# A change to a kernel

A Trainium2 kernel in raw Bass. Each change is traced through the code before it is run; then its result is given, and at the end why.

## The inputs

From the reference program:

~~~python
D_MODEL = 1024
BATCH = 1
SEQ = 1024
DEPTH = 2
SSM_HEADS = 16
SSM_HEAD_DIM = 64
SSM_INNER = SSM_HEADS * SSM_HEAD_DIM
SSM_GROUPS = 2
SSM_STATE = 128
SSM_CONV = 5
SSM_CHUNK = 128
SSM_XBC = SSM_INNER + 2 * SSM_GROUPS * SSM_STATE
POOL_WIDTH = D_MODEL
POOL_WINDOWS = (2, 4, 8, 16)
POOL_GROUP = POOL_WIDTH // len(POOL_WINDOWS)
EVEN_IN = SSM_INNER + SSM_XBC + 2 * SSM_HEADS + POOL_WIDTH
EVEN_MIX = SSM_INNER + POOL_WIDTH
ATT_HEADS = 8
ATT_HEAD_DIM = 64
ATT_BLOCK = 128
REL_BUCKETS = 32
REL_MAX_DIST = 128
FF = 2816
FF_CONV = 3
EPS = 1e-6
N_EVEN = (DEPTH + 1) // 2
N_ODD = DEPTH // 2
kernel_name = 'hybrid_ssd_pool_diffattn_encoder'
~~~

The reference program's inputs, by name, type and shape:

~~~text
x: float32 [1, 1024, 1024]
c: float32 [1, 1024]
norm_g: float32 [2, 4, 1024]
w_ada: float32 [2, 1024, 6144]
b_ada: float32 [2, 6144]
e_w_in: float32 [1, 1024, 3616]
e_conv_w: float32 [1, 5, 1536]
e_conv_b: float32 [1, 1536]
e_dt_bias: float32 [1, 2, 16]
e_a_log: float32 [1, 2, 16]
e_d_skip: float32 [1, 16]
e_ssm_norm: float32 [1, 1024]
e_pool_w: float32 [1, 4, 256, 256]
e_pool_scale: float32 [1, 1024]
e_w_out: float32 [1, 2048, 1024]
o_w_qkv: float32 [1, 1024, 3072]
o_lam_q1: float32 [1, 64]
o_lam_k1: float32 [1, 64]
o_lam_q2: float32 [1, 64]
o_lam_k2: float32 [1, 64]
o_subln: float32 [1, 128]
o_w_o: float32 [1, 1024, 1024]
rel_table: float32 [32, 8]
f_w_up: float32 [2, 1024, 5632]
f_conv_w: float32 [2, 3, 2816]
f_conv_b: float32 [2, 2816]
f_w_down: float32 [2, 2816, 1024]
~~~

## The kernel

This version passes the check below. Parts that the changes do not touch are left out, as marked.

~~~python
from contextlib import ExitStack
import numpy as np
import concourse.bass as bass
from concourse import mybir
P = 128
SEQ = 1024
D = 1024
KT = D // P
CH = SEQ // P
HALF = 512
SSM_HEADS, SSM_HEAD_DIM, SSM_GROUPS, SSM_STATE = 16, 64, 2, 128
HPG = SSM_HEADS // SSM_GROUPS
SSM_XBC = 1024 + 2 * SSM_GROUPS * SSM_STATE
POOL_WINDOWS = (2, 4, 8, 16)
ATT_HEADS, ATT_DH = 8, 64
FF = 2816
EPS = 1e-6
LAM_INIT = 0.8 - 0.6 * float(np.exp(-0.3))
MASKED = -float(2 ** 100)
STRIP = 2048 - P
F32 = mybir.dt.float32
F32R = mybir.dt.float32r
ALU = mybir.AluOpType
ACT = mybir.ActivationFunctionType
ds = bass.ds
P_BADA, P_C, P_SSMN, P_PSC, P_SUBLN = 0, 96, 104, 112, 120
P_NG, P_CW = 0, 64
P_FCW, P_FCB, P_CB = 0, 66, 110
U_DT, U_U, U_XS, U_Z = 0, 1, 9, 21
U_OUTB, U_OUTA = 29, 37
# ... lines 31 to 37 stand in the diff
    with ctx:
        base = (nc.sbuf_base + 31) // 32 * 32
        KB = 1024
        def at(name, kb, shape, dt=F32):
            return nc.alloc_sbuf_tensor_at(name, shape, dt, offset=base + int(kb * KB))
        def sem(name):
            return ctx.enter_context(nc.semaphore(name))
        X = at("x_res", 0, [P, KT, SEQ])
        Hh = at("h_hi", 32, [P, KT, SEQ], F32R)
        Hl = at("h_lo", 64, [P, KT, SEQ], F32R)
        Hf = at("h_unnormed", 32, [P, KT, SEQ])
        w_raw = at("w_raw", 96, [P, 2, 1024])
        w_hi = at("w_hi", 104, [P, 2, 1024], F32R)
        w_lo = at("w_lo", 112, [P, 2, 1024], F32R)
        AR = 120
        w_f = at("w_first", AR, [P, 2, 1024])
        sq_sum = at("square_sum", AR + 36.25, [P, SEQ])
        sq = at("squares", AR + 40.5, [P, 2, SEQ])
        O = at("mix_out", AR + 49, [P, KT, SEQ])
        xin = at("x_in", AR, [P, CH, D])
        rows = at("param_rows", AR + 32, [P, 4, P])
# ... lines 59 to 64 stand in the diff
        CPW = 1028
        cp = at("conv_in", AR + 64, [P, 2, CPW])
        ca = at("conv_acc", AR + 72.25, [P, 2, SEQ])
        UPW = 1040
        up = at("pool_in", AR, [P, 2, UPW])
        ta = at("pool_a", AR + 8.25, [P, 2, UPW])
        tb = at("pool_b", AR + 16.5, [P, 2, UPW])
        pg = at("pool_g", AR + 25, [P, 2, SEQ])
        pool_w = at("pool_w", AR + 33, [P, 8, 256])
        edge = at("pool_edge", AR + 41, [P, 4, 16])
        dt_row = at("dt_rows", AR + 42, [P, SEQ])
        MS = AR + 82
        ident = at("ident", MS, [P, P])
        ones = at("ones", MS + 0.5, [P, P])
        par = at("params", MS + 1, [P, 4, P])
        mods = at("mods", MS + 3, [P, 96])
        coef = at("coef", MS + 3.375, [P, 8, 8])
        cs_c = at("silu_c", MS + 3.625, [P, 8])
        std = at("std", MS + 3.6875, [P, 8])
        rs = at("rstd", MS + 3.75, [P, 8])
        eps = at("eps", MS + 3.8125, [P, 8])
        lamv = at("lam_v", MS + 3.875, [P, 8])
        ada_r = [at("ada_part0", AR + 80.25, [P, 256]), at("ada_part1", MS + 4.25, [P, 256])]
        nlam = at("neg_lam", MS + 3.9375, [P, 8])
        NR = ADA_END - ADA_START
        pick = at("pick_row", MS + 5.25, [P, 2 * NR - 1])
        SHIFTS = ((0, 3), (1, 0), (1, 3))
        bhl = at("shift_split", MS + 5.5625, [P, len(SHIFTS), KT, 2], F32R)
        cv = at("shift_product", MS + 5.75, [P, 2, 2])
        c_in = at("shift_in_out", MS + 5.78125, [P, 2])
        pG = ctx.enter_context(nc.psum_tensor("psum_gemm", [P, 2, 1024], F32))
        pM = ctx.enter_context(nc.psum_tensor("psum_misc", [P, 2, 1024], F32))
        def scratch(name, shape):
            return nc.dram_tensor(name, shape, F32, kind="Internal").ap()
        z_dram = scratch("z_scratch", [KT, P, SEQ])
        yp_dram = scratch("yp_scratch", [KT, P, SEQ])
        acc_dram = scratch("acc_scratch", [KT, P, SEQ])
        o_dram = scratch("o_scratch", [ATT_HEADS, P, SEQ])
        dt_dram = scratch("dt_scratch", [32, SEQ])
        f_dram = scratch("bias_scratch", [ATT_HEADS, 2048])
        skew_dram = scratch("skew_scratch", [ATT_HEADS, P, STRIP])
        x_dram = scratch("x_scratch", [KT, P, SEQ])
        act_dram = scratch("ffn_act_scratch", [FF // P, P, SEQ])
        s_xsp = sem("x_moved")
        X_OUT, X_BACK = 32, 48
        s_loaded = [sem("w_loaded0"), sem("w_loaded1")]
        s_hi, s_lo, s_used = sem("w_hi_done"), sem("w_lo_done"), sem("w_used")
        s_par, s_xin = sem("params_then_resident_loaded2"), [sem("x_then_resident_loaded0"), sem("x_then_resident_loaded1")]
        s_atl, s_lam, s_f, s_fc, s_fs = (sem("att_tables_then_resident_loaded3"), sem("lambda_steps"), sem("bias_rows_done"),
                                                  sem("bias_rows_copied"), sem("bias_saved"))
        s_lexp = sem("lambda_exp")
        s_ident = sem("pool_constants_done")
        s_tap = sem("conv_first_tap")
        s_parT, s_parC = sem("params_transposed"), sem("params_copied")
        s_cs = sem("silu_c_done")
        s_xT, s_xC = sem("x_transposed"), sem("x_copied")
        s_adaF = [sem(f"ada_first_then_piece_loaded{n}") for n in range(4)]
# ... lines 122 to 127 stand in the diff
        s_t1, s_nh, s_nlV, s_nlP = sem("scaled"), sem("norm_hi_done"), sem("norm_lo_dve"), sem("norm_lo_pool")
        s_resV = sem("residual_added")
        s_hf, s_pair, s_wf = sem("unnormed_done"), sem("first_pair_step"), sem("w_first_loaded")
        s_raw = sem("unnormed_copied")
        s_small = sem("dve_steps_done")
        AT_FIRST, AT_KQ = (11, 23), 19
        s_pconst = sem("pool_const_then_ffn_act_saved")
        s_evin = [sem("inproj_evacuated0"), sem("inproj_evacuated1")]
        s_win, s_edge, s_pg = sem("window_then_t3_sum"), sem("edges_done"), sem("pool_g_done")
        s_ypm, s_ype = sem("yp_product"), sem("yp_evacuated")
        s_yps = [sem("yp_saved0"), sem("yp_saved1")]
        s_dts = sem("dt_saved")
        s_cch, s_conv, s_silu = sem("conv_step"), sem("conv_done"), sem("silu_done")
        s_zs = [sem("z_saved0"), sem("z_saved1")]
        s_init = sem("pads_zeroed")
        def unit_src(w, kt0, nk, c0, cw):
            return w.rearrange("(k p) n -> p k n", p=P)[:, ds(kt0, nk), ds(c0, cw)]
        def load_unit(sp, u0, i, src):
            s, nk = u0 % 2, src.shape[1]
            if u0 >= 2:
                sp.wait_ge(s_lo, u0 - 1 + 2 * i)
            sp.dma_start(w_raw[:, s, :].rearrange("p (k c) -> p k c", k=nk), src).then_inc(s_loaded[s], 16)
        def split_hi(act, u0, i=0):
            s = u0 % 2
            act.wait_ge(s_loaded[s], 16 * (u0 // 2 + 1) + 16 * i)
            if u0 >= 2:
                act.wait_ge(s_used, u0 - 1 + 2 * i)
            act.activation(w_hi[:, s], w_raw[:, s], ACT.Copy).then_inc(s_hi, 1)
        def split_lo(dve, u0, i=0):
            s = u0 % 2
            dve.wait_ge(s_hi, u0 + 1 + 2 * i)
            dve.tensor_tensor(w_lo[:, s], w_raw[:, s], w_hi[:, s].bitcast(F32), ALU.subtract).then_inc(s_lo, 1)
        def gemm_tile(pe, u0, ps, nk=KT, cw=P, m=0, rh=None, rl=None, k_wait=None, ks=None):
            s = u0 % 2
            for k in ks or range(nk):
                if k_wait:
                    k_wait(k)
                wh = w_hi[:, s, k * cw + m * P:k * cw + m * P + P]
                wl = w_lo[:, s, k * cw + m * P:k * cw + m * P + P]
                for n in range(2):
                    o, c = ps[:, n * HALF:(n + 1) * HALF], slice(n * HALF, (n + 1) * HALF)
                    pe.matmul(o, wh, rh[:, k, c], start=(k == 0), stop=False)
                    pe.matmul(o, wh, rl[:, k, c], start=False, stop=False)
                for n in range(2):
                    o, c = ps[:, n * HALF:(n + 1) * HALF], slice(n * HALF, (n + 1) * HALF)
                    last = pe.matmul(o, wl, rh[:, k, c], start=False, stop=(k == nk - 1))
            return last
        KIND = "xOOXOXOXO"
        add_p = [sum({"x": 0, "O": 0, "X": 0}[c] for c in KIND[:e]) for e in range(10)]
        add_v = [sum({"x": KT - 1, "O": KT - 1, "X": KT - 1}[c] for c in KIND[:e]) for e in range(10)]
        splits = [sum(KIND[f] in "xX" or f == 1 for f in range(e)) for e in range(10)]
        LO_POOL = 0
        def o_squares_act(act, e, ready):
# ... lines 181 to 197 left out
        def sums_pe(pe, tile, first=True, last=True):
            for c in range(CH):
                mm = pe.matmul(pM[:, 1, c:c + 1], tile[:, c * P:(c + 1) * P], ones[:, 0:1],
                               start=(first and c == 0), stop=last, skip_group_check=True)
# ... lines 202 to 210 left out
        def std_act(act, e):
            act.wait_ge(s_squ, e + 1)
            act.activation(std[:, 0:8], pM[:, 1, 0:8], ACT.Sqrt, bias=eps[:, 0:1], scale=1.0 / D).then_inc(s_std, 1)
# ... lines 214 to 223 left out
        def shift_pe(pe, e, u, x):
            s = (u + x) % 2
            pe.wait_ge(s_lo, u + x + 1)
            for w in (w_hi, w_lo):
                for k in range(KT):
                    mm = pe.matmul(pG[:, 0, 2 * x:2 * x + 2], w[:, s, k * P:(k + 1) * P],
                                   bhl[:, e // 2 - 1, k], start=(w is w_hi and k == 0), stop=(w is w_lo and k == KT - 1),
                                   skip_group_check=True)
            mm.then_inc(s_used, 1)
        def shift_act(act, u):
            act.wait_ge(s_used, u + 2)
            act.activation(cv[:].rearrange("p x b -> p (x b)"), pG[:, 0, 0:4], ACT.Copy)
# ... lines 236 to 266 left out
        def residual(who, eng, e, g, a=None, u=None):
# ... lines 268 to 284 left out
            elif who == "act":
                std_act(eng, e)
                if not last:
                    shift_act(eng, u)
                    for k in range(KT):
                        eng.wait_ge(s_resV, res_v(e, k))
                        eng.activation(Hf[:, k], X[:, k], ACT.Copy, scale=a(k)).then_inc(s_hf, 1)
# ... lines 292 to 306 left out
        def norm(who, eng, e, src, a, b, between=None, after_first=None):
# ... lines 308 to 319 left out
            if who == "pe":
# ... lines 321 to 323 left out
                if e == 0:
                    eng.wait_ge(s_fc, 4)
                    for _ in range(4):
                        eng.matmul(pG[:, 1, HALF:], X[:, 0, 0:P], X[:, 0, 0:HALF], start=True, stop=True)
            elif who == "act":
                std_act(eng, e)
                between(eng)
                for k in range(KT):
# ... lines 332 to 339 left out
                    else:
                        eng.activation(Hh[:, k], O[:, k], ACT.Copy).then_inc(s_nh, 1)
# ... lines 342 to 375 left out
        def ada_owner(b):
            if b < ADA_START:
                return s_adaV, ADA_DVE.index(b) + 1
            return s_adaV, len(ADA_DVE) + b - ADA_START + 1
        def ada_src(eng, b):
            if b >= ADA_END:
                ge(eng, s_late[b % 2], 16 * ((b - ADA_END) // 2 + 1))
                return ada_wl[:, b % 2]
            if b < ADA_START:
                eng.wait_ge(s_adaF[b // 2], 16)
                return ada_w0[:, b // 2, :, (b % 2) * 256:(b % 2) * 256 + 256]
            eng.wait_ge(s_adaL[b % 2], 16 * ((b - ADA_START) // 2 + 1))
            return ada_w[:, b % 2]
        def ada_part(b):
            if b < ADA_START:
                return ada_w0[:, b // 2, 0, (b % 2) * 256:(b % 2) * 256 + 256]
            return ada_wl[:, b % 2, 0] if b >= ADA_END else ada_r[b % 2][:]
        def ada_dve(dve, b):
            w = ada_src(dve, b)
            n = 7 * (ada_owner(b)[1] - 1)
            for k in range(KT):
                c = cs_c[:, k:k + 1]
                if k:
                    dve.wait_ge(s_avc, n + k)
                if k == KT - 1 and ADA_START + 2 <= b < ADA_END:
                    dve.wait_ge(s_red, b - 1)
                if k == 0:
                    dve.tensor_scalar(w[:, 0], w[:, 0], c, None, ALU.mult).then_inc(s_avc, 1)
                elif k < KT - 1:
                    dve.scalar_tensor_tensor(w[:, 0], w[:, k], c, w[:, 0], ALU.mult, ALU.add).then_inc(s_avc, 1)
                else:
                    dve.scalar_tensor_tensor(ada_part(b), w[:, k], c, w[:, 0], ALU.mult, ALU.add).then_inc(s_adaV, 1)
        def ada_pe(pe, b):
            pe.wait_ge(*ada_owner(b))
            if b >= ADA_END:
                r = b - ADA_END
                pe.matmul(pG[0:NR, 0, 512:768], pick[:, NR - 1 - r:2 * NR - 1 - r], ada_part(b), start=(r == 0),
                          stop=(b == ADA_ALL - 1), skip_group_check=True).then_inc(s_red, 1)
                return
            if b >= ADA_START:
                r = b - ADA_START
                pe.matmul(pM[0:NR, 1, 512:768], pick[:, NR - 1 - r:2 * NR - 1 - r], ada_r[b % 2][:], start=(r == 0),
                          stop=(r == NR - 1), skip_group_check=True).then_inc(s_red, 1)
                return
            for m in range(2):
                last = pe.matmul(pM[:, 1, 512 + 2 * b + m:513 + 2 * b + m], ada_part(b)[:, m * P:(m + 1) * P],
                                 ones[:, 0:1], start=True, stop=True)
            last.then_inc(s_red, 1)
        def ada_load(sp, b):
            if b >= ADA_START + 2:
                sp.wait_ge(*ada_owner(b - 2))
            l, c = divmod(b * 256, 6 * D)
            sp.dma_start(ada_w[:, b % 2], unit_src(io["w_ada"][l], 0, 8, c, 256)).then_inc(s_adaL[b % 2], 16)
        w_in = io["e_w_in"][0]
        w_out = io["e_w_out"][0]
        def pool_tile(j):
            return 2 * (3 - j // 2) + j % 2
        def in_cols(u):
            if u < U_U:
                return 1024 + SSM_XBC + 32 - P
            if u < U_XS:
                return 1024 + SSM_XBC + 32 + pool_tile(u - U_U) * P
            if u < U_Z:
                return 1024 + (u - U_XS) * P
            return (u - U_Z) * P
        def ada_of(u):
            if u < U_U:
                return []
            if u < U_XS:
                return [ADA_START + u - U_U - 2] if u >= U_U + 2 else []
            if u < U_Z:
                b = ADA_XS + sum(ADA_IN_XS[:u - U_XS])
                return list(range(b, b + ADA_IN_XS[u - U_XS]))
            if u - U_Z < 5:
                return [ADA_Z + 2 * (u - U_Z), ADA_Z + 2 * (u - U_Z) + 1]
            return [ADA_Z + 10 + u - U_Z - 5] if u < U_OUTB - 1 else []
        block = ctx.enter_context(nc.Block())
        def sp_program(sp):
            n_par = 0
            def prow(tile, r0, ap):
                nonlocal n_par
                sp.dma_start(rows[r0:r0 + ap.shape[0], tile, :], ap).then_inc(s_par, 16)
                n_par += 1
            prow(0, P_BADA, io["b_ada"].rearrange("l (r c) -> (l r) c", c=P))
            prow(0, P_C, io["c"].rearrange("a (r c) -> (a r) c", c=P))
            prow(0, P_SSMN, io["e_ssm_norm"].rearrange("a (r c) -> (a r) c", c=P))
            prow(0, P_PSC, io["e_pool_scale"].rearrange("a (r c) -> (a r) c", c=P))
            prow(0, P_SUBLN, io["o_subln"])
            prow(1, P_NG, io["norm_g"].rearrange("l j (r c) -> (l j r) c", c=P))
            prow(1, P_CW, io["e_conv_w"][0].rearrange("j (r c) -> (j r) c", c=P))
            prow(2, P_FCW, io["f_conv_w"][0].rearrange("j (r c) -> (j r) c", c=P))
            prow(2, P_FCB, io["f_conv_b"].rearrange("l (r c) -> (l r) c", c=P))
            prow(2, P_CB, io["e_conv_b"].rearrange("a (r c) -> (a r) c", c=P))
            prow(3, P_FCW, io["f_conv_w"][1].rearrange("j (r c) -> (j r) c", c=P))
            assert n_par == 11
            sp.dma_start(onehot[:], io["bucket_onehot"]).then_inc(s_atl, 16)
# ... lines 472 to 481 stand in the diff
                        load_unit(sp, u, 0, unit_src(w_in, 0, 8, in_cols(u), P))
                sp.dma_start(ada_w0[:, n], unit_src(io["w_ada"][0], 0, 8, n * 512, 512)).then_inc(s_adaF[n], 16)
            sp.wait_ge(s_xC, KT)
            sp.wait_ge(s_fs, 16)
            sp.dma_start(pool_w[:], io["e_pool_w"][0].rearrange("g (k p) d -> p (g k) d", p=P)).then_inc(s_pconst, 16)
            sp.dma_start(edge[:], io["pool_edge"].rearrange("(o g) e -> o g e", o=1).to_broadcast([P, 4, 16])
                         ).then_inc(s_pconst, 16)
            load_unit(sp, 2, 0, unit_src(w_in, 0, 8, in_cols(2), P))
            sp.wait_ge(s_nlV, KT)
            for u in range(0, U_OUTB):
                if u + 3 < U_OUTB:
                    load_unit(sp, u + 3, 0, unit_src(w_in, 0, 8, in_cols(u + 3), P))
                elif u + 3 < U_OUTB + 2:
                    load_unit(sp, u + 3, 0, unit_src(w_out, 8, 8, (u + 3 - U_OUTB) * P, P))
                for b in ada_of(u + 1) if u + 1 < U_OUTB else ():
                    ada_load(sp, b)
                if U_XS <= u + 1 < U_Z and not ADA_IN_XS[u + 1 - U_XS]:
                    q = (u + 1 - U_XS) // 6 * 4
                    sp.dma_start(x_dram[q:q + 4].rearrange("k p s -> p k s"), X[:, q:q + 4]).then_inc(s_xsp, 16)
            stream_rest(sp)
        def stream_rest(sp):
            def pairs(u0, n, src):
                with sp.Fori(0, n // 2) as i:
                    for s in range(2):
                        load_unit(sp, u0 + s, i, src(2 * i + s))
            pairs(U_OUTB + 2, 6, lambda j: unit_src(w_out, 8, 8, (j + 2) * P, P))
            pairs(U_OUTA, 8, lambda j: unit_src(w_out, 0, 8, j * P, P))
            ffn_stream(sp, 0, U_FFN0)
            wq = io["o_w_qkv"][0]
            ge(sp, s_wl, RING)
            for v in range(3 * ATT_HEADS):
                if v == 2:
                    ge(sp, s_pp, RING - 1)
                    load_first(sp, 4, U_ATT, [unit_src(wq, 0, 8, c * P, P) for c in (8, 0)])
                if v == 4:
                    sp.wait_ge(s_resV, res_v(4, KT - 1))
                    sp.dma_start(x_dram.rearrange("k p s -> p k s"), X[:]).then_inc(s_xsp, 16)
                h, j = v // 3, v % 3
                load_unit(sp, U_ATT + v, 0, unit_src(wq, 0, 8, (h + 8 * (1, 0, 2)[j]) * P, P))
            for j in range(8):
                if j == 4:
                    sp.wait_ge(s_xsp, X_BACK + 16)
                    sp.wait_ge(s_ol, 2 * KT)
                    sp.dma_start(X[:], x_dram.rearrange("k p s -> p k s")).then_inc(s_xsp, 16)
                load_unit(sp, U_WO + j, 0, unit_src(io["o_w_o"][0], 0, 8, j * P, P))
            ffn_stream(sp, 1, U_FFN1)
        def ffn_stream(sp, layer, u0):
            L = layer
            wu, wd = io["f_w_up"][L], io["f_w_down"][L]
            def up_src(x, t):
                return unit_src(wu, 0, 8, x * FF + t * P, P)
            def store(t):
# ... lines 534 to 585 left out
                if x == 128:
                    store(21)
                    for m in (10, 11) if L else ():
                        load_piece(m)
                if x == 113:
                    ge(sp, s_wl, RING * L + 7 * 16 + 6)
                    ge(sp, s_ps, 4 * (PAIRS * L + 17))
                    for r in range(4):
                        load_resident(r)
                if 120 <= x < 116 + len(PIECES) and not (L and x in (126, 127)):
                    load_piece(x - 116)
                if x == 119:
                    ge(sp, s_wl, RING * L + 7 * 17 + 6)
                    ge(sp, s_ps, 4 * (PAIRS * L + 18))
                    for m in range(4):
                        load_piece(m)
                for r in range(4, 44):
                    if r not in range(22, 26) and res_step(r - 4) == x:
                        load_resident(r)
                if x == 135:
                    ge(sp, s_xf, 48 * L + 16)
                    ge(sp, s_pp, RING * L + 7 * 17 + 3)
                    n = KT if L else 4
                    sp.dma_start(X[:, 0:n], x_dram[0:n].rearrange("k p s -> p k s")).then_inc(s_xf, 16)
                m = x - RING_UP
                for n, step in enumerate(LATE_AT):
                    if not L and m == step:
                        late_load(sp, ADA_END + n)
                if not L and m == LATE_END:
                    ge(sp, s_red, ADA_ALL + 1)
                    sp.dma_start(X[:, 4:KT], x_dram[4:KT].rearrange("k p s -> p k s")).then_inc(s_xf, 16)
                if x == 150:
                    for r in range(22, 26):
                        load_resident(r)
        def setup_pool(pool):
            pool.memset(ident[:], 0.0).then_inc(s_ident, 1)
            pool.memset(ones[:], 1.0).then_inc(s_ident, 1)
            pool.memset(eps[:], EPS).then_inc(s_ident, 1)
            pool.memset(pick[:], 0.0).then_inc(s_ident, 1)
            pool.wait_ge(s_ident, 4)
            pool.memset(pick[:, NR - 1:NR], 1.0).then_inc(s_ident, 1)
            pool.affine_select(out=ident[:], in_=ident[:], compare_op=ALU.not_equal, fill=1.0, base=0,
                               pattern=[[-1, P]], channel_multiplier=1).then_inc(s_ident, 1)
            pool.wait_ge(s_fc, 4)
            pool.dma_start(f_dram, frow[:]).then_inc(s_fs, 16)
            pool.wait_ge(s_small, 1)
        PR = (121, 124, 122, 66)
        def setup_pe(pe):
            pe.wait_ge(s_ident, 6)
            pe.wait_ge(s_par, 16 * 11)
            for t in range(4):
                last = pe.transpose(pM[:, 0, t * P:t * P + PR[t]], rows[0:PR[t], t, :], ident[0:PR[t], 0:PR[t]])
            last.then_inc(s_parT, 1)
# ... lines 639 to 670 stand in the diff
                dve.tensor_copy(par[:, t, 0:PR[t]], pM[:, 0, t * P:t * P + PR[t]]).then_inc(s_parC, 1)
            dve.wait_ge(s_atl, 96)
            lv = lamv[0:64, 0:4].rearrange("p (a b) -> p a b", b=2)
            dve.tensor_tensor(lamv[0:64, 4:6], lv[:, :, 0], lv[:, :, 1], ALU.mult).then_inc(s_lam, 1)
            dve.wait_ge(s_lexp, 1)
            dve.scalar_tensor_tensor(nlam[:, 0:1], nlam[:, 2:3], -LAM_INIT, nlam[:, 1:2], ALU.add, ALU.subtract
                                     ).then_inc(s_lam, 1)
# ... lines 678 to 687 stand in the diff
            for k in range(1, KT):
                if k >= 2:
# ... lines 690 to 717 stand in the diff
            dve.wait_ge(s_mods, 1)
            scale_coef(dve, 0, 0)
            dve.wait_ge(s_small, 1)
        def scale_coef(dve, layer, half):
            m = mods[:, layer * 48 + half * 24 + 8:layer * 48 + half * 24 + 16]
            g = par[:, 1, P_NG + layer * 32 + half * 16:P_NG + layer * 32 + half * 16 + 8]
            dve.scalar_tensor_tensor(coef[:, layer * 4 + half * 2], m, 1.0, g, ALU.add, ALU.mult).then_inc(s_small, 1)
        def gate_coef(dve, layer, half):
            m = mods[:, layer * 48 + half * 24 + 16:layer * 48 + half * 24 + 24]
            g = par[:, 1, P_NG + layer * 32 + half * 16 + 8:P_NG + layer * 32 + half * 16 + 16]
            dve.tensor_tensor(coef[:, layer * 4 + half * 2 + 1], m, g, ALU.mult).then_inc(s_small, 1)
        def ev_in_wait(pe, q, i=0):
            if q >= 2:
                pe.wait_ge(s_evin[q % 2], q // 2 + i)
        def inproj_pe(pe):
            def unit(u, hook=None):
                pe.wait_ge(s_lo, u + 1)
                ev_in_wait(pe, u)
                gemm_tile(pe, u, pG[:, u % 2], rh=Hh, rl=Hl, k_wait=hook).then_inc(s_used, 1)
            def pool_product(n):
                pe.wait_ge(s_pg, 2 * (n + 1))
                g = 3 - n
                for m in range(2):
                    for n in range(2):
                        q = 4 * (3 - g) + 2 * m + n
                        if q >= 3:
                            pe.wait_ge(s_ype, q - 2)
                        for k in range(2):
                            last = pe.matmul(pM[:, (q % 3) // 2, (q % 3) % 2 * HALF:(q % 3) % 2 * HALF + HALF],
                                             pool_w[:, 2 * g + k, m * P:(m + 1) * P],
                                             pg[:, k, n * HALF:(n + 1) * HALF], start=(k == 0), stop=(k == 1))
                        last.then_inc(s_ypm, 1)
            def hook_of(u):
                def hook(k):
                    if k == 4:
                        for b in ada_of(u - 2)[0 if U_XS <= u - 2 < U_Z else 1:]:
                            ada_pe(pe, b)
                    if k == 5 and u == U_XS:
                        pool_product(3)
                    if k == 7 and not U_XS <= u - 1 < U_Z:
                        for b in ada_of(u - 1)[:1]:
                            ada_pe(pe, b)
                    if U_Z <= u < U_Z + 4 and k in (2, 6):
                        xs_turn(pe, 2 * (u - U_Z) + k // 6)
                    if u == U_Z + 4 and k == 2:
                        dt_turn(pe)
                    if u == U_Z + 6 and k == 5:
                        cumsum_pe(pe)
                return hook
            pe.wait_ge(s_fc, 4)
            for q in range(2):
                pe.wait_ge(s_lo, q + 1)
# ... lines 770 to 786 left out
            for b in ada_of(U_OUTB - 2)[1:]:
                ada_pe(pe, b)
        def inproj_act(act):
            act.wait_ge(s_used, 1)
            act.activation(dt_row[96:128, :], pG[96:128, 0, :], ACT.Copy).then_inc(s_evin[0], 1)
            split_hi(act, 2)
            def yp_evac(q):
# ... lines 794 to 798 left out
                act.activation(t[:, m, n * HALF:(n + 1) * HALF],
                               pM[:, (q % 3) // 2, (q % 3) % 2 * HALF:(q % 3) % 2 * HALF + HALF], ACT.Copy,
                               scale=par[:, 0, P_PSC + 2 * g + m:P_PSC + 2 * g + m + 1]).then_inc(s_ype, 1)
            act.wait_ge(s_init, 4)
            for j in range(8):
# ... lines 804 to 808 left out
                act.activation(up[:, j % 2, 8:8 + SEQ], pG[:, u % 2], ACT.Copy).then_inc(s_evin[u % 2], 1)
# ... lines 810 to 819 left out
            for j in range(12):
# ... lines 821 to 823 left out
                act.activation(cp[:, s, 2:2 + SEQ], pG[:, u % 2], ACT.Copy).then_inc(s_evin[u % 2], 1)
# ... lines 825 to 829 left out
                act.activation(ca[:, s], cp[:, s, 0:SEQ], ACT.Identity, bias=par[:, 2, P_CB + j:P_CB + j + 1],
                               scale=par[:, 1, P_CW + j:P_CW + j + 1]).then_inc(s_tap, 1)
                if j:
                    silu(j - 1)
            for j in range(8):
# ... lines 835 to 847 left out
                if j == 7:
                    act.wait_ge(s_cs2, 2)
                    act.activation(T2[0:32, :], pM[0:32, 0], ACT.Copy).then_inc(s_T2h, 1)
# ... lines 851 to 853 left out
        def inproj_dve(dve):
# ... lines 855 to 864 left out
            for j in range(8):
# ... lines 866 to 869 left out
                for b in ada_of(u)[:1 if j >= 4 else 2]:
                    ada_dve(dve, b)
# ... lines 872 to 881 left out
                for b in ada_of(u)[1 if j >= 4 else 2:]:
                    ada_dve(dve, b)
            for j in range(12):
# ... lines 885 to 892 left out
                for b in ada_of(u):
                    ada_dve(dve, b)
            for j in range(8):
# ... lines 896 to 905 left out
                for b in ada_of(U_Z + j):
                    ada_dve(dve, b)
# ... lines 908 to 987 left out
        def late_load(sp, b):
# ... lines 989 to 993 left out
            sp.dma_start(ada_wl[:, b % 2], unit_src(io["w_ada"][l], 0, 8, c, 256)).then_inc(s_late[b % 2], 16)
# ... lines 995 to 1074 left out
        def ssd_loads(pool):
            pool.wait_ge(s_silu, 12)
            pool.dma_start(dtT[:], dt_dram).then_inc(s_sdl, 16)
            pool.dma_start(dskip[:], io["e_d_skip"].to_broadcast([P, 16])).then_inc(s_sdl, 16)
            pool.dma_start(dtb[:], io["e_dt_bias"].rearrange("a b c -> a (b c)").to_broadcast([P, 32])).then_inc(s_sdl, 16)
            pool.dma_start(alog[:], io["e_a_log"].rearrange("a b c -> a (b c)").to_broadcast([P, 32])).then_inc(s_sdl, 16)
# ... lines 1081 to 1122 left out
        def cumsum_pe(pe):
# ... lines 1124 to 1129 left out
            pe.matmul(pM[:, 0, 512:768], ones[:], aS[:], start=True, stop=True).then_inc(s_cs2, 1)
# ... lines 1131 to 1154 left out
        def xs_copy(act, c):
# ... lines 1156 to 1158 left out
            act.activation(xS[:, c], pM[:, 0], ACT.Copy).then_inc(s_xsc[c % 2], 1)
        def softplus_act(act):
            act.wait_ge(s_sp, 2)
            act.activation(sp_[:, 2], sp_[:, 1], ACT.Exp, scale=-1.0).then_inc(s_spe, 1)
# ... lines 1163 to 1169 left out
        def scores_act(act, g):
            act.wait_ge(s_bt, g + 2)
            act.activation(Gm[:, g], pM[:, 1 - g], ACT.Copy).then_inc(s_gm, 1)
# ... lines 1173 to 1371 left out
        def off_act(act):
            for k in range(KT):
# ... lines 1374 to 1377 left out
                act.activation(Hh[:, k], yp_in[:, k], ACT.Copy).then_inc(s_oh, 1)
            for j in range(8):
# ... lines 1380 to 1383 left out
                act.activation(acc_o[:], outb_ps(j), ACT.Copy).then_inc(s_evb, 1)
# ... lines 1385 to 1493 left out
        def outa_act(act):
            act.wait_ge(s_used, U_OUTA)
            for k in range(KT):
                act.wait_ge(s_yz, k + 1)
                act.activation(Hh[:, k], O[:, k], ACT.Copy, scale=ssm_norm(k)).then_inc(s_nh, 1)
# ... lines 1499 to 1505 left out
            act.activation(row_f[:], pM[:, 1], ACT.Copy).then_inc(s_rowc, 1)
# ... lines 1507 to 1607 left out
        s_gl, s_pl, s_rl, s_as = s_adaL, s_adaF, [*s_xin, s_par, s_atl], s_pconst
        START = {id(s): n for s, n in ((s_wh, 32), (s_wl, 16), (s_pp, 16), (s_cb, 16), (s_mul, 16), (s_th, 2), (s_rh, 4),
                                       (s_s1, 4), (s_c11, 8), (s_tr, 7), (s_tlV, 7), (s_rlV, 7), (s_dev, 7), (s_ps, 7),
                                       (s_tlO, 7), (s_rlP, 14), (s_t3, 20), (s_as, 32), (s_par, 176), (s_atl, 96), *((s, 224) for s in s_gl),
                                       (s_late[0], 15), (s_late[1], 14), *((s, 16) for s in (*s_pl, *s_xin)))}
# ... lines 1613 to 1628 left out
        def ring_hi(act, L, idx):
# ... lines 1630 to 1641 left out
            act.activation(Ah[:, idx % 7, 0:src.shape[1]], src, ACT.Copy).then_inc(s_wh, 1)
# ... lines 1643 to 1662 left out
        def res_hi(act, L, r):
            res_free(act, L, r)
            ge(act, s_rl[r % 4], 16 * (11 * L + r // 4 + 1))
            act.activation(resident(r % 22)[0], res_raw[:, r % 4], ACT.Copy).then_inc(s_rh, 1)
# ... lines 1667 to 1673 left out
        def x_turn(pe, n):
# ... lines 1675 to 1678 left out
            if n >= 2:
                ge(pe, s_xC, KT + n - 1)
# ... lines 1681 to 1683 left out
        def x_copy(act, n):
            ge(act, s_xT, KT + n + 1)
            act.activation(x_t[:, n], pG[:, n % 2].rearrange("p (c q) -> p c q", c=CH), ACT.Copy).then_inc(s_xC, 1)
        def gate_row_pe(pe):
            ge(pe, s_xC, 2 * KT)
# ... lines 1689 to 1694 left out
        def ffn_pe(pe, L, u0):
# ... lines 1696 to 1703 left out
            def product(idx, bank, right, ks, start, stop):
                slot = idx % 7
                ge(pe, s_wl, RING * L + idx + 1)
                for n, k in enumerate(ks):
                    bh, bl = right(k)
                    for w, b in ((Ah, bh), (Ah, bl), (Al, bh)):
                        mm = pe.matmul(bank, w[:, slot, n * P:(n + 1) * P], b, start=(start and n == 0 and w is Ah and b is bh),
                                       stop=(stop and n == len(ks) - 1 and w is Al), skip_group_check=True)
# ... lines 1712 to 1760 left out
            for m, (u, q) in enumerate(PIECES):
# ... lines 1762 to 1777 left out
                if not L and m - 4 in LATE:
                    ada_pe(pe, ADA_END + LATE.index(m - 4))
# ... lines 1780 to 1787 left out
        def ffn_first_act(act, L, u0):
            ge(act, s_init, 10 + 4 * L)
            ge(act, s_pair, KT * (2 * L + 1))
            act.activation(gp[:, 1:1 + SEQ], pG[:, 0], ACT.Copy).then_inc(s_gev, 1)
            act.activation(v_raw[:], pG[:, 1], ACT.Copy).then_inc(s_raw, 1)
        def ffn_act(act, L, u0):
            b = mod_of(L, 3)
            def gate(t):
# ... lines 1796 to 1798 left out
                act.activation(gate_in(t)[:, 1:1 + SEQ], pG[:, 0], ACT.Copy).then_inc(s_gev, 1)
            def value(t):
# ... lines 1801 to 1803 left out
                act.activation(val[:], pG[:, 1], ACT.Copy).then_inc(s_vev, 1)
# ... lines 1805 to 1814 left out
            act.activation(T1h[:], O[:, 0:4, HI_], ACT.Copy).then_inc(s_th, 1)
# ... lines 1816 to 1832 left out
            act.activation(T4h, O[:, 4:8, LO_], ACT.Copy).then_inc(s_th, 1)
# ... lines 1834 to 1836 left out
            for x in range(RING):
                p, i = divmod(x, 7)
                g = PAIRS * L + p
                if x < RING_UP and i == 0:
# ... lines 1841 to 1843 left out
                    act.activation(s1_t[:], BANKS["a"], ACT.Copy).then_inc(s_s1, 1)
                if x < RING_UP and i == 4:
                    ge(act, s_pp, RING * L + x + 1)
                    act.activation(gp[:, 1:1 + HALF], BANKS["a"], ACT.Copy).then_inc(s_c11, 1)
# ... lines 1848 to 1859 left out
                if L and s == 47:
                    ge(act, s_R, 9)
                    ge(act, s_as, 16 * 44)
                    act.activation(g_row[:], pG[:, 0], ACT.Copy).then_inc(s_raw, 1)
# ... lines 1864 to 1866 left out
                for k in range(KT):
# ... lines 1868 to 1870 left out
                    if L:
                        act.activation(pG[:, 0], O[:, k], ACT.Square, accum_out=ss[:, k:k + 1]).then_inc(s_sq, 1)
                        ge(act, s_sq, KT * 8 + k + 1)
                        act.activation(std[:, k:k + 1], ss[:, k:k + 1], ACT.Sqrt, bias=eps[:, 0:1], scale=1.0 / D
# ... lines 1875 to 1885 left out
        def ffn_dve(dve, L, u0):
# ... lines 1887 to 1983 left out
            for x in range(RING):
# ... lines 1985 to 2008 left out
                if not L and m in LATE:
                    ada_dve(dve, ADA_END + LATE.index(m))
# ... lines 2011 to 2028 left out
        def finish(dve, c):
            ge(dve, s_dev, 16 + 8 + c + 1)
            if c == 0:
                ge(dve, s_raw, 5)
                ge(dve, s_xC, 2 * KT)
# ... lines 2034 to 2131 left out
        def att_first_act(act):
            act.wait_ge(s_pair, 2 * KT)
            for j in range(2):
                act.activation(t_kq[j][:], pG[:, 1 - j], ACT.Copy, scale=(1.0, -ATT_DH ** -0.5)[j]).then_inc(s_raw, 1)
# ... lines 2136 to 2144 left out
        def att_pe(pe):
# ... lines 2146 to 2187 left out
            def av(g):
# ... lines 2189 to 2194 left out
                for c in range(CH):
                    pe.matmul(o, aT[:, i, 0, c], v_hl[:, h % 2, c], start=(c == 0), stop=False, skip_group_check=True)
                    mm = pe.matmul(o[:, 0:P], aT[:, i, 1, c], v_hl[:, h % 2, c, 0], start=False, stop=(c == CH - 1),
                                   skip_group_check=True)
# ... lines 2199 to 2244 left out
        def att_act(act):
            def kq_hi(h, j, n):
                group_done(act, h, j, n)
                c = slice(n * HALF, (n + 1) * HALF)
                act.activation(qk[h % 2][(2, 0)[j]][:, c], bank(h, j, n), ACT.Copy, scale=(1.0, -ATT_DH ** -0.5)[j]
                               ).then_inc(s_kqh, 1)
            def v_copy(h, n):
# ... lines 2252 to 2256 left out
                act.activation(v_t[:, n * HALF:(n + 1) * HALF], bank(h, 2, n), ACT.Copy).then_inc(s_vt, 1)
# ... lines 2258 to 2260 left out
            def probs(g):
                s8 = g % 8
                for m in range(2):
                    act.wait_ge(s_add, 2 * g + m + 1)
                    t = E0[:, g % 3] if m == 0 else E1[:, g % 2]
                    act.activation(t, t, ACT.Exp, bias=mn[:, s8, m:m + 1], scale=-1.0, accum_out=sums[:, s8, m:m + 1]
                                   ).then_inc(s_pe, 1)
            def a_hi(g):
# ... lines 2269 to 2271 left out
                act.activation(aT[:, g % 2, 0], pG[:, 1].rearrange("p (c q) -> p c q", c=CH), ACT.Copy).then_inc(s_aTh, 1)
            def o_part(g):
# ... lines 2274 to 2277 left out
                act.activation(o_p[:, i], pG[:, 0, 256 * i + P:256 * i + 2 * P], ACT.Copy, scale=inv[:, g % 8, 0:1]
# ... lines 2279 to 2283 left out
            def o_std(h):
                act.wait_ge(s_osq, CH * (h + 1))
                act.activation(o_sd[:, h % 2], o_ss[:, h % 2], ACT.Sqrt, bias=eps[:, 0:1], scale=1.0 / P).then_inc(s_osd, 1)
            def v_hi(h):
                act.wait_ge(s_vT, h + 1)
                act.activation(v_hl[:, h % 2, :, 0], pG[:, 1].rearrange("p (c e) -> p c e", c=CH), ACT.Copy
                               ).then_inc(s_vh, 1)
            def o_copy(h):
                act.wait_ge(s_oT, h + 1)
                act.activation(v_t[:], pG[:, 1], ACT.Copy, scale=nlam[:, 4:5]).then_inc(s_oe, 1)
# ... lines 2294 to 2335 left out
        def o_hi(act, k):
            act.wait_ge(s_ord[k == 6], 16)
            act.activation(Hh[:, k], o_raw[:, k], ACT.Copy).then_inc(s_oh, 1)
        def att_dve(dve):
# ... lines 2340 to 2345 left out
            def add_bias(g):
                h, b = g // CH, g % CH
                for m in range(2):
# ... lines 2349 to 2356 left out
                    dve.tensor_tensor_reduce(out=t, in0=pM[:, m],
                                             in1=strip[h % 2][:, (CH - 1 - b) * P:(CH - 1 - b) * P + SEQ], scale=1.0,
# ... lines 2359 to 2475 left out
        def wo_act(act):
            act.wait_ge(s_oT, ATT_HEADS)
            act.activation(Hh[:, LAST], pG[:, 1], ACT.Copy, scale=nlam[:, 4:5]).then_inc(s_oh, 1)
# ... lines 2479 to 2563 left out
def shape_tables():
# ... lines 2565 to 2569 left out
    onehot = (np.arange(32)[:, None] == bucket[None, :]).astype(np.float32)
# ... lines 2571 to 2575 left out
    return {"bucket_onehot": onehot, "pool_edge": edge}
def kernel(**inputs):
# ... lines 2578 to 2580 left out
    arrays, io = {}, {}
    for name, a in [(n, inputs[n]) for n in _INS] + list(shape_tables().items()):
        a = np.ascontiguousarray(a)
        arrays[f"in_{name}"] = a
        io[name] = nc.dram_tensor(f"in_{name}", a.shape, mybir.dt.from_np(a.dtype), kind="ExternalInput").ap()
    out = nc.dram_tensor("out_0", (1, SEQ, D), F32, kind="ExternalOutput").ap()
    build(nc, io, out)
    r = _run(nc, [arrays], core_ids=[0])
    return r.results[0]["out_0"]
~~~

## The check

Each version is built for the chip and then run in the instruction-level simulator with its race detector on. The run must end, and the outputs must be finite and agree with the reference within bounds. A version can fail by a data race, a semaphore race, a deadlock, NaN or inf, wrong values, a read of memory that it has not written, or a refusal by the build. The simulator fills memory that was never written with NaN and refuses most reads of bytes that still belong to an earlier tile. The race detector takes semaphore waits and drains, with what follows from them, as order. Queue order serves between TensorE's matmuls and transposes, except in the row-tile case below; on another engine it does not order a compute instruction's write after an earlier compute instruction's read, whatever the distance. It also counts as data races, when nothing orders them, two engines on one PSUM bank and 32-partition quadrant, reads included; two matmuls from different row tiles of one tiling mode into one bank and quadrant; and two Pool instructions in which different Q7 cores both read or both write the same 16 partitions, the cores being counted from each operand's start partition. A wait on an engine's compute instruction covers its earlier compute instructions. Most reads of SBUF or PSUM bytes last written under another tensor's name are refused, padding included.

## Change 1, to the kernel above

~~~diff
--- before.py
+++ after.py
@@ -31,7 +31,7 @@
 U_FFN0, U_ATT, U_WO, U_FFN1 = 45, 53, 77, 85
 PAIR_LAG = 2
 ADA_START, ADA_XS, ADA_Z, ADA_END, ADA_ALL = 8, 14, 24, 36, 48
-ADA_PE, ADA_DVE = (0, 1, 2, 4), (3, 5, 6, 7)
+ADA_PE, ADA_DVE = (0, 1, 2, 4, 6), (3, 5, 7)
 ADA_IN_XS = (1, 1, 1, 1, 1, 0, 1, 1, 1, 1, 1, 0)
 def build(nc, io, out):
     ctx = ExitStack()
@@ -59,6 +59,7 @@
         onehot = at("onehot", AR + 34, [32, 2048])
         frow = at("bias_rows", AR + 34, [ATT_HEADS, 2048])
         relt = at("rel_table", AR + 42, [32, ATT_HEADS])
+        ada_row = at("ada_rows_first", AR + 25, [P, 5 * 256])
         xbc = at("xbc_T", AR, [P, 12, SEQ])
         ada_w = at("ada_w", AR + 48, [P, 2, 8, 256])
         ada_w0 = at("ada_w_first", 32, [P, ADA_START // 2, 8, 512])
@@ -122,6 +123,7 @@
         s_adaL, s_mods = [sem("ada_then_pair_loaded0"), sem("ada_then_pair_loaded1")], sem("mods_done")
         s_adaV, s_avc = sem("ada_batch_dve"), sem("ada_step_dve")
         s_red = sem("ada_part_summed")
+        s_arow, s_arowC = sem("ada_row_done"), sem("ada_row_copied")
         s_sq, s_squ, s_std, s_rs, s_R = sem("squared"), sem("squares_summed"), sem("std_done"), sem("rstd_done"), sem("rstd_rows")
         s_addV = sem("square_added")
         s_nt = sem("norm_shifted")
@@ -472,10 +474,6 @@
             sp.dma_start(relt[:], io["rel_table"]).then_inc(s_atl, 16)
             for n, nm in enumerate(("o_lam_q1", "o_lam_k1", "o_lam_q2", "o_lam_k2")):
                 sp.dma_start(lamv[0:64, n:n + 1], io[nm].rearrange("a (d o) -> (a d) o", o=1)).then_inc(s_atl, 16)
-            for n in range(2):
-                sp.dma_start(xin[:, :, n * HALF:(n + 1) * HALF],
-                             io["x"][0].rearrange("(c p) d -> p c d", p=P)[:, :, n * HALF:(n + 1) * HALF]
-                             ).then_inc(s_xin[n], 16)
             for n in range(ADA_START // 2):
                 if n == 3:
                     for u in range(2):
@@ -639,32 +637,32 @@
             pe.wait_ge(s_lam, 1)
             pe.matmul(pG[:, 0, 0:2], ones[0:64, :], lamv[0:64, 4:6], start=True, stop=True).then_inc(s_f, 1)
             pe.wait_ge(s_lexp, 1)
-            pe.wait_ge(s_atl, 96)
-            for n in range(4):
-                pe.matmul(pG[0:8, n // 2, (n % 2) * HALF:(n % 2) * HALF + HALF], relt[:], onehot[:, n * HALF:(n + 1) * HALF],
-                          start=True, stop=True).then_inc(s_f, 1)
             for j in range(KT):
                 if j % 4 == 0:
                     pe.wait_ge(s_xin[j // 4], 16)
-                if j < 2:
-                    pe.wait_ge(s_fc, 2 * j + 2)
-                else:
+                if j >= 2:
                     pe.wait_ge(s_xC, j - 1)
                 for c in range(CH):
                     last = pe.transpose(pG[:, j % 2, c * P:(c + 1) * P], xin[:, c, j * P:(j + 1) * P], ident[:])
                 last.then_inc(s_xT, 1)
             pe.wait_ge(s_cs, 1)
-            for b in (0, 1):
-                ada_direct_pe(pe, b)
+            pe.wait_ge(s_xC, KT)
+            for n in range(3):
+                ada_row_pe(pe, n)
             pe.wait_ge(s_addV, KT - 1)
             sums_pe(pe, O[:, 0])
-            ada_direct_pe(pe, 2)
         def setup_act(act):
+            for n in range(2):
+                act.dma_start(xin[:, :, n * HALF:(n + 1) * HALF],
+                              io["x"][0].rearrange("(c p) d -> p c d", p=P)[:, :, n * HALF:(n + 1) * HALF]
+                              ).then_inc(s_xin[n], 16)
             act.wait_ge(s_parC, 4)
             act.activation(cs_c[:], par[:, 0, P_C:P_C + 8], ACT.Silu).then_inc(s_cs, 1)
             act.wait_ge(s_f, 1)
             act.activation(nlam[:, 1:3], pG[:, 0, 0:2], ACT.Exp).then_inc(s_lexp, 1)
             x_squares_act(act, lambda k: act.wait_ge(s_xC, k + 1))
+            for n in range(3):
+                ada_row_act(act, n)
         def setup_dve(dve):
             dve.wait_ge(s_parT, 1)
             for t in range(4):
@@ -678,10 +676,6 @@
             dve.wait_ge(s_parC, 4)
             dve.tensor_scalar(nlam[:, 4:5], par[:, 0, P_SUBLN:P_SUBLN + 1], 1.0 - LAM_INIT, None, ALU.mult
                               ).then_inc(s_lam, 1)
-            for n in range(4):
-                dve.wait_ge(s_f, n + 2)
-                dve.tensor_scalar(frow[:, n * HALF:(n + 1) * HALF], pG[0:8, n // 2, (n % 2) * HALF:(n % 2) * HALF + HALF],
-                                  -1.0, None, ALU.mult).then_inc(s_fc, 1)
             for j in range(KT):
                 dve.wait_ge(s_xT, j + 1)
                 dve.tensor_copy(X[:, j], pG[:, j % 2]).then_inc(s_xC, 1)
@@ -690,28 +684,55 @@
                     dve.wait_ge(s_addV, k - 1)
                 add_squares(dve, 0, 0, k, s_addV)
             ada_dve(dve, ADA_DVE[0])
-        def ada_direct_pe(pe, b):
-            w = ada_src(pe, b)
+        def ada_row_ps(n):
+            return pM[0:1, 1, 768:1024] if n == 4 else pG[0:1, 0, n * 256:(n + 1) * 256]
+        def ada_row_pe(pe, n):
+            w = ada_src(pe, ADA_PE[n])
+            for k in range(KT):
+                last = pe.matmul(ada_row_ps(n), cs_c[:, k:k + 1], w[:, k], start=(k == 0), stop=(k == KT - 1),
+                                 skip_group_check=True)
+            last.then_inc(s_arow, 1)
+        def ada_row_act(act, n):
+            act.wait_ge(s_arow, n + 1)
+            act.activation(ada_row[0:1, n * 256:(n + 1) * 256], ada_row_ps(n), ACT.Copy).then_inc(s_arowC, 1)
+        def ada_turn_pe(pe, n):
+            b = ADA_PE[n]
+            pe.wait_ge(s_arowC, n + 1)
             for m in range(2):
-                for k in range(KT):
-                    last = pe.matmul(pM[:, 1, 512 + 2 * b + m:513 + 2 * b + m], w[:, k, m * P:(m + 1) * P], cs_c[:, k:k + 1],
-                                     start=(k == 0), stop=(k == KT - 1), skip_group_check=True)
+                last = pe.matmul(pM[:, 1, 512 + 2 * b + m:513 + 2 * b + m],
+                                 ada_row[0:1, n * 256 + m * P:n * 256 + (m + 1) * P], ones[0:1, 0:1], start=True, stop=True,
+                                 skip_group_check=True)
             last.then_inc(s_red, 1)
         def ada_first_pe(pe):
-            for b in range(3, ADA_START):
-                if b in ADA_PE:
-                    ada_direct_pe(pe, b)
-                else:
-                    ada_pe(pe, b)
+            ada_row_pe(pe, 3)
+            pe.wait_ge(s_atl, 96)
+            for n in range(4):
+                if n >= 2:
+                    pe.wait_ge(s_fc, n - 1)
+                pe.matmul(pG[0:8, 1, (n % 2) * HALF:(n % 2) * HALF + HALF], relt[:], onehot[:, n * HALF:(n + 1) * HALF],
+                          start=True, stop=True).then_inc(s_f, 1)
+            for n in range(3):
+                ada_turn_pe(pe, n)
+            ada_pe(pe, ADA_DVE[0])
+            ada_row_pe(pe, 4)
+            ada_turn_pe(pe, 3)
+            ada_pe(pe, ADA_DVE[1])
+            ada_turn_pe(pe, 4)
+            ada_pe(pe, ADA_DVE[2])
         def first_split_act(act):
+            ada_row_act(act, 3)
+            for n in range(4):
+                act.wait_ge(s_f, n + 2)
+                act.activation(frow[:, n * HALF:(n + 1) * HALF], pG[0:8, 1, (n % 2) * HALF:(n % 2) * HALF + HALF], ACT.Copy,
+                               scale=-1.0).then_inc(s_fc, 1)
             split_hi(act, 0)
             split_hi(act, 1)
+            ada_row_act(act, 4)
         def first_mods_dve(dve):
             ada_dve(dve, ADA_DVE[1])
-            ada_dve(dve, ADA_DVE[2])
             for u in range(2):
                 split_lo(dve, u)
-            ada_dve(dve, ADA_DVE[3])
+            ada_dve(dve, ADA_DVE[2])
             dve.wait_ge(s_red, ADA_START)
             dve.wait_ge(s_parC, 4)
             dve.tensor_tensor(mods[:, 0:16], pM[:, 1, 512:528], par[:, 0, 0:16], ALU.add).then_inc(s_mods, 1)
~~~

### Trace

**Step 1. Inventory, in diff order.**
- H1: `ADA_PE` becomes (0,1,2,4,6) and `ADA_DVE` becomes (3,5,7).
- H2: new tensor `ada_row`, 5 KiB at AR+25..30, inside `xin` (AR..32) and `pg` (AR+25..33).
- H3: new semaphores `s_arow`, `s_arowC`.
- H4: SP no longer loads `xin`.
- H5: `setup_pe` loses the four bias-row matmuls, their `s_atl` wait and the `s_fc` waits for j<2. It gains `s_xC >= KT` and three `ada_row_pe` calls in place of the direct products.
- H6: `setup_act` issues the `xin` DMAs and ends with `ada_row_act` 0..2.
- H7: `setup_dve` loses the `frow` evacuation.
- H8: new row helpers; `ada_first_pe` holds row 3, bias rows, turns and row 4. `first_split_act` evacuates row 3, the bias rows and row 4. `first_mods_dve` has one batch fewer.

**Step 2. Counts.** `ADA_START` is 8. The `s_red` increments before mods are five turns plus `ada_pe` for 3, 5 and 7, giving 8. This meets `dve.wait_ge(s_red, ADA_START)`. `ada_owner(3)` is 1, (5) is 2, (7) is 3, and b=8 gives 3+0+1=4, consecutive. In `ada_dve`, n = 7*(owner-1) follows, so `s_avc` stays consistent.

**Step 3. xin load on ACT.** The two DMAs have no operand that anything wrote before, and they still increment `s_xin[0]` and `s_xin[1]` by 16 each. PE waits for 16 at j=0 and j=4. ACT may issue a DMA. This is sound.

**Step 4. Does `ada_row` overwrite live `xin`?** The first write is ACT's copy after `s_arow >= 1`. PE raises that after `pe.wait_ge(s_xC, KT)`, so all eight transposes have been read back by DVE. The transposes had completed before that. The `xin` bytes are dead. The turn reads only partition 0 of `ada_row`, bytes that ACT wrote under that name, after `s_arowC >= n+1`. Closed.

**Step 5. Operand shapes.** `cs_c[:, k:k+1]` is [128,1] stationary and `w[:, k]` is [128,256] moving, so the output is [1,256], which fits `pG[0:1, 0, n*256:...]`. The turn uses `ada_row[0:1, 128 columns]` and `ones[0:1,0:1]`, K=1, giving [128,1]. Both start at partition 0. Legal.

**Step 6. Where do the rows land?** A PSUM bank is 512 fp32.
- n=0: pG columns 0..255, bank 0.
- n=1: columns 256..511, bank 0.
- n=2: columns 512..767, bank 1.
- n=3: columns 768..1023, bank 1.
- n=4: pM half 1, columns 768..1023, the pM bank 3 that also holds columns 512..767.

All are on partition 0, quadrant 0. Within PE, row 1's `start=(k == 0)` clears only the bits of bank 0. Row 0's data is complete and stays. The values are not harmed by this.

**Step 7. Can ACT read row 0 while PE writes row 1?** PE runs, for n=0, eight matmuls and `last.then_inc(s_arow, 1)`. It goes on to n=1, where `ada_src(pe, 1)` waits only `s_adaF[0] >= 16`, already met for b=0. Its eight matmuls then write bank 0. ACT runs `act.wait_ge(s_arow, n + 1)`, for n=0 a wait for 1, and reads `ada_row_ps(0)` in bank 0, quadrant 0. Row 1's increment takes `s_arow` to 2, which ACT's first read does not wait for. PE does not wait for `s_arowC >= 1` before row 1.

Could an earlier wait order them? ACT's prior printed waits are `s_parC`, `s_f` and `s_xC`. They lie before the rows and cannot follow row 1. PE's `s_addV` wait comes after the row loop. Nothing orders the read of row 0 after row 1's writes or before them. The Trainium skill's PSUM page says a TensorE write and a ScalarE read in one bank and quadrant collide even at disjoint columns. This is a bank conflict.

**Step 8. Row 2 against row 3.** ACT reads row 2 (bank 1) after `s_arow >= 3`. `ada_first_pe` opens with `ada_row_pe(pe, 3)`, writing bank 1, and waits only for `s_adaF[2]`. The first printed wait on `s_arowC` stands after the bias rows, in `ada_turn_pe`. The lines between setup and this call are left out, so this pair is probable but not fully shown.

**Step 9. Row 4.** After `ada_row_pe(pe, 4)`, PE issues `ada_turn_pe(pe, 3)`, which waits `s_arowC >= 4`, and then `ada_pe` for 5, waiting on `s_adaV`. Both write pM bank 3, all quadrants. ACT reads `pM[0:1, 1, 768:1024]` after `s_arow >= 5`. `s_arowC` 4 precedes that read and does not order it. `ada_turn_pe(pe, 4)` waits for 5, too late for the first two. A second certain unordered pair.

**Step 10. Bias rows.** They use pG banks 2 and 3, alternating. n=2 waits `s_fc >= 1` and n=3 waits `s_fc >= 2`, so ACT has read the earlier row of that bank. Their operand `onehot` shares bytes with `frow`, but each copy overwrites only the columns that its own matmul has finished reading. `sq_sum` and `sq` also cover parts of `onehot` and `relt`. Where the first squares are stored is left out, so no claim is made.

**Step 11. Deadlock?** Pool waits `s_fc >= 4`, now raised by ACT in `first_split_act`. ACT there waits on `s_arow` 4 and `s_f` 2..5, which PE supplies in `ada_first_pe` without needing the splits. The `s_fc >= 4` wait in `norm` would block only if `ada_first_pe` came after it. That placement is in left-out lines and no printed line shows a cycle. DVE's `split_lo` needs `s_hi` 1 and 2, which ACT reaches after the bias rows. No cycle is visible.

**Step 12. Weighing.** The row 0/row 1 pair is met first, lies in printed lines, and is unordered on every schedule. The row 4 pair repeats the fault. Deadlock and overwritten bias tables remain possible only through unseen lines. The forecast is that the race detector reports a PSUM bank conflict between PE's row 1 matmuls and ACT's copy of row 0 in pG bank 0.

Verdict before the run: it fails with a data race (chance of passing: 6 in 100).

### Result

The version failed with a data race.

~~~text
PsumBankConflict: PSUM bank conflict (core 0): Activation READ(psum_gemm) and the earlier PE WRITE(psum_gemm) both use PSUM bank 0, partitions 0-31, and nothing orders them: the earlier instruction is PE instruction #85 and engine Activation is only synchronized with PE instructions through #77.
Prior Instruction I-1590 :  PE Matmult out=[dt.float32@psum_gemm_set+256:[[2048, 1], [1, 256]]] in=[dt.float32@ada_w_first_68_set+3840:[[16384, 128], [1, 256]], dt.float32@silu_c_83_set+7:[[8, 128], [1, 1]]] start_tensor_calc=False stop_tensor_calc=True tile_size=(128, 32) tile_position=(0, 0)  update:S[ada_row_done]++1
Current Instruction I-16188 : ACT Activation wait:S[ada_row_done]>=1 out=[dt.float32@ada_rows_first_65_set:[[1280, 1], [1, 256]]] in=[dt.float32@psum_gemm_set:[[2048, 1], [1, 256]], 0, 1, 0] func=ActivationFunctionType.Copy  update:S[ada_row_copied]++1
~~~

## Trying a fix

Step 7 found it. The message's PE write at `psum_gemm_set+256`, #85, is the last matmul of row 1. Activation's read of row 0, with `S[ada_row_done]>=1`, is synchronized only through #77, row 0's last. Step 8 suspects the same slip for row 3, and step 9 names it for row 4.

~~~diff
--- before.py
+++ after.py
@@ -688,4 +688,6 @@
             return pM[0:1, 1, 768:1024] if n == 4 else pG[0:1, 0, n * 256:(n + 1) * 256]
         def ada_row_pe(pe, n):
+            if n in (1, 3):
+                pe.wait_ge(s_arowC, n)
             w = ada_src(pe, ADA_PE[n])
             for k in range(KT):
@@ -715,7 +717,7 @@
                 ada_turn_pe(pe, n)
             ada_pe(pe, ADA_DVE[0])
-            ada_row_pe(pe, 4)
             ada_turn_pe(pe, 3)
             ada_pe(pe, ADA_DVE[1])
+            ada_row_pe(pe, 4)
             ada_turn_pe(pe, 4)
             ada_pe(pe, ADA_DVE[2])
~~~

Rows 1 and 3 now start only after ACT has copied the row in their bank. Row 4 now follows turn 3 and batch 5, and turn 4 already waits for its copy, so no PE write to that bank falls between. ACT's copies need nothing later from PE, and every count stays. The remaining risk is left-out code: PE may reach `norm`'s `s_fc` wait before `ada_first_pe`, or the first squares may cover `relt`. A pass is likely. Chance of passing: 79 in 100.

The patched version passed the check.

The run confirms the cause, and the patch cures the fault; it was not run on a chip. The wait before row 1 gives up the overlap of row 1 with the copy of row 0. Separate pG banks for rows 0 to 3 in `ada_row_ps`, with a wait before the bias rows, might be another mend; it was not run, it depends on how left-out lines use pG, and row 4 would still need its own order. The run tested the waits and the move of row 4 together, so neither is proven alone.

## Why change 1 failed

The rule comes from the check and from the Trainium skill's PSUM page: a PE write and an Activation read in one bank and 32-partition quadrant need an order, even at disjoint columns.

Before the change, the direct products went to `pM[:, 1, 512:528]`. Those columns were first read by DVE after `s_red` reached `ADA_START`, behind every product, and no ACT copy stood between them.

A chip could be harmed: by the PSUM page, overlapping accesses raise `PSUM_COLLISION` and can give wrong read data.

The trace in hindsight. The forecast before the run was right, and step 7 decided it. The counts of step 2 hold as well: five turns plus three `ada_pe` give `s_red` 8.

Step 8's pair of rows 2 and 3 rested partly on left-out lines. Step 9's pair is in printed lines, but the failing run stopped before reaching it. The patched version orders both.

The doubts on overwritten bias tables in step 10 and on deadlock in step 11 rested on left-out lines. The patched version keeps the bias rows in place and passed, which settles them for the simulator.

To carry over. When several small PSUM results share one tile and are handed over by a counting semaphore, map each to its 2 KiB bank. Check that each engine's read waits for every neighbouring matmul already free to write that bank and quadrant, or that the matmul waits for the read.
